# A change to a kernel

A Trainium2 kernel in raw Bass. Each change is traced through the code before it is run; then its result is given, and at the end why.

## The inputs

From the reference program:

~~~python
D_MODEL = 2048
BATCH = 1
SEQ = 256
DEPTH = 1
CHUNK = 64
N_BRANCH = 4
BRANCH_WIDTH = D_MODEL // 2
POOL_WIDTH = BRANCH_WIDTH
POOL_WINDOWS = (2, 4, 8, 16)
POOL_GROUP = POOL_WIDTH // len(POOL_WINDOWS)
SSD_INNER = BRANCH_WIDTH
SSD_HEADDIM = 64
SSD_HEADS = SSD_INNER // SSD_HEADDIM
SSD_STATE = 128
SSD_GROUPS = 4
SSD_HPG = SSD_HEADS // SSD_GROUPS
SSD_CONV = 4
SSD_CONV_DIM = SSD_INNER + 2 * SSD_GROUPS * SSD_STATE
SSD_NORM_GROUPS = SSD_GROUPS
HGRN_KDIM = 128
HGRN_HEADS = BRANCH_WIDTH // HGRN_KDIM
HGRN_VDIM = BRANCH_WIDTH // HGRN_HEADS
HGRN_KEY_WIDTH = HGRN_HEADS * HGRN_KDIM
HGRN_VAL_WIDTH = HGRN_HEADS * HGRN_VDIM
MEM_TOKENS = 256
MEM_HEADS = 4
MEM_WIDTH = BRANCH_WIDTH
MEM_HEAD_DIM = MEM_WIDTH // MEM_HEADS
IN_SPLITS = (POOL_WIDTH, SSD_INNER, SSD_CONV_DIM, SSD_HEADS,
             HGRN_KEY_WIDTH, HGRN_KEY_WIDTH, HGRN_VAL_WIDTH, HGRN_VAL_WIDTH,
             MEM_WIDTH, N_BRANCH * D_MODEL)
IN_COLS = sum(IN_SPLITS)
N_EXPERTS = 64
~~~

The reference program's inputs, by name, type and shape:

~~~text
x: float32 [1, 256, 2048]
mem: float32 [1, 256, 2048]
w_in: float32 [1, 2048, 17424]
conv_w: float32 [1, 4, 2048]
conv_b: float32 [1, 2048]
dt_bias: float32 [1, 16]
a_log: float32 [1, 16]
d_skip: float32 [1, 16]
ssd_norm: float32 [1, 1024]
pool_w: float32 [1, 4, 256, 256]
pool_scale: float32 [1, 1024]
hgrn_lb: float32 [1, 1024]
hgrn_norm: float32 [1, 128]
w_mem_kv: float32 [1, 2048, 2048]
w_branch: float32 [1, 4, 1024, 2048]
w_o: float32 [1, 2048, 2048]
ln1_g: float32 [1, 2048]
ln1_b: float32 [1, 2048]
w_router: float32 [1, 2048, 64]
router_bias: float32 [1, 64]
w_exp_gate: float32 [1, 64, 2048, 256]
w_exp_up: float32 [1, 64, 2048, 256]
w_exp_down: float32 [1, 64, 256, 2048]
w_sh_gate: float32 [1, 2048, 256]
w_sh_up: float32 [1, 2048, 256]
w_sh_down: float32 [1, 256, 2048]
ln2_g: float32 [1, 2048]
ln2_b: float32 [1, 2048]
~~~

## The kernel

This version passes the check below. Parts that the changes do not touch are left out, as marked.

~~~python
import concourse.bass as bass
from concourse import mybir
from concourse.alu_op_type import AluOpType as ALU
f32 = mybir.dt.float32
f32r = mybir.dt.float32r
i32 = mybir.dt.int32
u8 = mybir.dt.uint8
ACT = mybir.ActivationFunctionType
AX = mybir.AxisListType
P = 128
D = 2048
S = 256
TT = S // P
KT = D // P
PARTS = 4
UK, UC = 8, 256
HALVES = 9
QMEM, POOL, FGT, QRY, XS, BC, OGATE, VAL, ZG = range(HALVES)
UP = 2 * HALVES
DBLK = D // UC
UM = 12
N_X = 4
N_KV = 16
# ... lines 24 to 27 left out
N_D0 = N_S0 + 4
N_UNITS = N_D0 + 2
START = 1
RAW, SPLIT = 3, 2
E = 64
TOPK, GROUPS, TOPG = 8, 8, 4
PAIRS = E // 2
CAP = 64
ROUTED_SCALE = 2.5
MASK_SCORE = -1e4
FE = 256
ALPHA = 2.0 ** 0.25
EPS = 1e-5
LEVELS = 9
NP = 28
def build_trunk(nc, units, params, hnorm, wdt, dtb, alog, poolm, poolw, xtok, lnp, wrt, rbias, wgu, wd, out):
    base = 16512
    def at(name, kb, shape, dt=f32):
        return nc.alloc_sbuf_tensor_at(name, shape, dt, offset=base + int(kb * 1024))
# ... lines 47 to 51 left out
    ident = at("ident", 88, [P, P])
    later = at("later", 88.5, [P, P])
    upto = at("upto", 89, [P, P])
    before = at("before", 89.5, [P, P])
# ... lines 56 to 113 left out
    N_CONST = 14
# ... lines 115 to 121 left out
    htok = at("h", 144, [P, TT, D])
    lng = [at("ln1_gain", 96, [P, D]), at("ln2_gain", 64, [P, D])]
    lnb = [at("ln1_bias", 104, [P, D]), at("ln2_bias", 72, [P, D])]
    bns = at("bns", 204, [P, TT, 4, 6])
# ... lines 126 to 137 left out
    EE = [P, TT, E]
# ... lines 139 to 149 left out
    acc = at("acc", 128, [P, TT, D])
    EP = E + 4
    rank = at("rank", 205.5, [P, TT, EP])
    wgt = at("wgt", 206.25, [P, TT, EP])
    slots = at("slots", 94.75, [P, CAP])
    rounds = at("rounds", 207.25, [P, 1], i32)
    rcnt = at("rcnt", 207.3125, [P, 4])
    wgu_t = [at("wgu0", 0, [P, 4, 4, 2 * FE]), at("wgu1", 160, [P, 4, 4, 2 * FE])]
    wd_t = [at("wd0", 112, [P, 2, D]), at("wd1", 96, [P, 2, D])]
    xg = at("xg", 32, [P, KT, 2 * CAP])
    yehi = at("ye_hi", 40, [P, D], f32r)
    yelo = at("ye_lo", 48, [P, D], f32r)
    pick = at("pick", 56, [P, TT, 2, CAP])
    pickw = at("pickw", 57, [P, TT, 2, CAP])
    pickT = at("pickT", 58, [P, TT, P], f32r)
    pickwT = at("pickwT", 62, [P, TT * P])
    wslot = at("wslot", 63, [P, 1])
    eth = at("eth", 59, [P, FE])
    eact = at("eact", 60, [P, FE])
    eactT = at("eactT", 61, [P, 2, P])
    bank = [nc.alloc_psum_tensor(f"bank{b}", [P, 512], f32) for b in range(8)]
    def sem(name):
        return nc.alloc_semaphore(name)
    raw_full = [sem(f"raw_full{s}") for s in range(RAW)]
    hi_done, lo_done, unit_used = sem("hi_done"), sem("lo_done"), sem("unit_used")
# ... lines 175 to 177 left out
    NH = 8
# ... lines 179 to 209 left out
    og = {n: sem("out_" + n) for n in
         "x_in res_ok ln_in stats_ok sd_ok nrm_ok scaled_ok tr_ps hi_ok lo_ok ln_ch w_in whi_ok wlo_ok".split()}
    rt = {n: sem("router_" + n) for n in "ps sum_ok lg_ps exp_ok sel_ok rk_ps ch rounds_ok ready".split()}
    sh = {n: sem("shared_" + n) for n in "th_ok a_ok hi_ok lo_ok acc_ok ch dps".split()}
    ex = {n: sem("expert_" + n) for n in
         "gu_free wslot_ok y_split pick_ok pickw_ok ga_ps xg_act xg_dve gu_ps th_ok a_ok ch at_ps at_ok pt_ps pt_ok y_ps y_ok "
         "sc_ps acc_ok zero round_end out_ok g2".split()}
    gu_full = [sem(f"expert_gu_full{c}") for c in range(4)]
    d_full = [sem(f"expert_d_full{c}") for c in range(2)]
    VC = 35
# ... lines 220 to 225 left out
    def _(sp):
        for u in range(RAW):
            sp.dma_start(raw[u][:, :], units[u]).then_inc(raw_full[u], 16)
        sp.dma_start(wdt_raw[:, :], wdt).then_inc(dt_in, 16)
        sp.dma_start(par[:, :, :], params).then_inc(par_in, 16)
        sp.dma_start(hnw[:, 0:1], hnorm).then_inc(par_in, 16)
        sp.dma_start(dtbias[:, :], dtb).then_inc(par_in, 16)
        sp.dma_start(aneg[:, :], alog).then_inc(par_in, 16)
        with sp.Fori(1, N_UNITS // RAW) as r:
            for u in range(RAW):
                sp.wait_ge(hi_done, r * RAW + (u + 1 - RAW))
                sp.wait_ge(lo_done, r * RAW + (u + 1 - RAW))
                sp.dma_start(raw[u][:, :], units[r * RAW + u]).then_inc(raw_full[u], 16)
        def load_down(pair):
            for c in range(2):
                for j in range(2):
                    sp.dma_start(wd_t[j][:, c, :], wd[pair * 2 + j, c]).then_inc(d_full[c], 16)
        def load_pair(it, pair):
            for c in range(4):
                for j in range(2):
                    sp.wait_ge(ex["gu_free"], it * 4 + (c - 3) + START)
                    sp.dma_start(wgu_t[j][:, c, :, :], wgu[pair * 2 + j, c]).then_inc(gu_full[c], 16)
            sp.wait_ge(ex["y_ps"], it * 4 + START)
            load_down(pair)
        sp.wait_ge(sh["dps"], 8)
        sp.wait_ge(rt["rounds_ok"], 1)
        load_down(0)
        with sp.Fori(1, PAIRS) as pair:
            load_pair(pair, pair)
        n_rounds = sp.value_load(rounds[0:1, 0:1], min_val=1, max_val=4)
        with sp.If(n_rounds > 1):
            with sp.Fori(1, n_rounds) as b:
                with sp.Fori(0, PAIRS) as pair:
                    load_pair(b * PAIRS + pair, pair)
        for t in range(TT):
            for c in range(2):
                sp.wait_ge(og["scaled_ok"], 4 * TT + t * 4 + c * 2 + 2)
                sl = slice(c * 1024, (c + 1) * 1024)
                sp.dma_start(out[t * P:(t + 1) * P, sl], acc[:, t, sl]).then_inc(ex["out_ok"], 16)
        sp.wait_ge(ex["out_ok"], 32 * TT)
    started = [s[n] for n in "cv_ok cx_ps dec_ps dp_ps gs_ok kk_ok o_ps oss_ps p_ok pt_ps sc_ps vh_ok x_ok x_ps y1_ok "
                             "y_ps yh_ok yp_ps ys_ok yss_ps".split()]
# ... lines 268 to 270 left out
    def _(pool):
# ... lines 272 to 321 left out
        for t in range(TT):
            pool.dma_start(htok[:, t, :], xtok[t * P:(t + 1) * P, :]).then_inc(og["x_in"], 16)
        pool.dma_start(wrt_raw[:, :, :], wrt).then_inc(og["w_in"], 16)
        pool.dma_start(lng[0][:, :], lnp[0].partition_broadcast(P)).then_inc(og["ln_in"], 16)
        pool.dma_start(lnb[0][:, :], lnp[1].partition_broadcast(P)).then_inc(og["ln_in"], 16)
        pool.wait_ge(unit_used, N_UNITS - N_X)
        pool.dma_start(lng[1][:, :], lnp[2].partition_broadcast(P)).then_inc(ex["g2"], 16)
        pool.dma_start(lnb[1][:, :], lnp[3].partition_broadcast(P)).then_inc(ex["g2"], 16)
    @block.tensor
    def _(pe):
        pe.wait_ge(lo_done, N_X)
        pe.wait_ge(const_ok, N_CONST)
        pe.wait_ge(dt_w, 2)
# ... lines 335 to 592 left out
        pe.wait_ge(rt["rounds_ok"], 1)
        pe.wait_ge(sh["acc_ok"], 8)
        n_rounds = pe.value_load(rounds[0:1, 0:1], min_val=1, max_val=4)
        with pe.Fori(0, n_rounds) as b:
            def gather(g):
                pe.wait_ge(ex["pick_ok"], b * (PAIRS + 2) + (g + 1))
                for k4 in range(4):
                    pe.wait_ge(ex[("xg_act", "xg_dve")[k4 % 2]], b * (2 * PAIRS + 2) + (g * 2 + k4 // 2) + START)
                    for k in range(4):
                        for t in range(TT):
                            mi = nc.tensor.matmul(bank[k4 % 2][:, k * P:(k + 1) * P],
                                                  htok[:, t, (4 * k4 + k) * P:(4 * k4 + k + 1) * P],
                                                  pick[:, t, :, :].rearrange("p j s -> p (j s)"),
                                                  start=t == 0, stop=t == TT - 1)
                    mi.then_inc(ex["ga_ps"], 1)
            def scatter(i):
                for t in range(TT):
                    for c in range(4):
                        pe.wait_ge(ex["acc_ok"], b * (8 * PAIRS + 8) + i * 8 + max(0, 4 * t + c - 1) + START)
                        for j, y in enumerate((yehi, yelo)):
                            mi = nc.tensor.matmul(bank[6 + c % 2][:, :], pickT[:, t, :], y[:, c * 512:(c + 1) * 512],
                                                  start=j == 0, stop=j == 1)
                        mi.then_inc(ex["sc_ps"], 1)
            gather(0)
            with pe.Fori(0, PAIRS) as pair:
                it = b * PAIRS + pair
                pe.wait_ge(ex["xg_act"], b * (2 * PAIRS + 2) + (pair * 2 + 2) + START)
                pe.wait_ge(ex["xg_dve"], b * (2 * PAIRS + 2) + (pair * 2 + 2) + START)
                pe.wait_ge(ex["a_ok"], it + START)
                for c in range(4):
                    pe.wait_ge(gu_full[c], it * 32 + 32)
                    for k in range(4):
                        for j in range(2):
                            mi = nc.tensor.matmul(bank[3][CAP * j:CAP * j + CAP, :], xg[:, 4 * c + k, CAP * j:CAP * j + CAP],
                                                  wgu_t[j][:, c, k, :], start=c == 0 and k == 0, stop=c == 3 and k == 3)
                    mi.then_inc(ex["gu_free"], 1)
                gather(pair + 1)
                pe.wait_ge(ex["a_ok"], it + 1 + START)
                pe.wait_ge(ex["pt_ok"], it + START)
                for f in range(2):
                    mi = nc.tensor.transpose(bank[2][:, f * P:(f + 1) * P], eact[:, f * P:(f + 1) * P], ident[:, :])
                mi.then_inc(ex["at_ps"], 1)
                pe.wait_ge(ex["zero"], b * 3 + 3)
                pe.wait_ge(ex["y_split"], it * 4 + START)
                scatter(pair)
                pe.wait_ge(ex["pickw_ok"], it + 1)
                pe.wait_ge(ex["at_ok"], it + 1)
                for t in range(TT):
                    mi = nc.tensor.transpose(bank[2][:, S + t * P:S + (t + 1) * P],
                                             pickw[:, t, :, :].rearrange("p j s -> p (j s)"), ident[:, :])
                mi.then_inc(ex["pt_ps"], 1)
                for c in range(4):
                    pe.wait_ge(ex["y_split"], it * 4 + max(0, c - 1) + START)
                    for f in range(2):
                        pe.wait_ge(d_full[f], it * 32 + 32)
                        for j in range(2):
                            mi = nc.tensor.matmul(bank[4 + c % 2][CAP * j:CAP * j + CAP, :], eactT[:, f, CAP * j:CAP * j + CAP],
                                                  wd_t[j][:, f, c * 512:(c + 1) * 512], start=f == 0, stop=f == 1)
                    mi.then_inc(ex["y_ps"], 1)
            pe.wait_ge(ex["y_split"], b * (4 * PAIRS) + 4 * PAIRS + START)
            pe.wait_ge(ex["pt_ok"], b * PAIRS + PAIRS + START)
            scatter(PAIRS)
    @block.scalar
    def _(act):
# ... lines 657 to 663 left out
        def hi(n, u, count):
            act.wait_ge(raw_full[u % RAW], count)
            act.wait_ge(unit_used, n - N_X - SPLIT + 1)
            nc.scalar.activation(whi[u % SPLIT][:, :], raw[u % RAW][:, :], ACT.Copy).then_inc(hi_done, 1)
# ... lines 668 to 806 left out
        def norm_part(k):
            act.wait_ge(og["stats_ok"], k + 1)
            nc.scalar.activation(bnr[:, :, 1:2], bnr[:, :, 0:1], ACT.Sqrt).then_inc(og["sd_ok"], 1)
# ... lines 810 to 812 left out
        for k2 in range(KT // 2):
            act.wait_ge(og["tr_ps"], k2 + 1)
            nc.scalar.activation(hhi[:, 2 * k2:2 * k2 + 2, :], bank[3 + k2 % 4][:, :].rearrange("p (k t) -> p k t", k=2),
                                 ACT.Copy).then_inc(og["hi_ok"], 1)
        for n in (N_S0, N_S0 + 1):
            hi(n, n, (n // RAW + 1) * 16)
        act.wait_ge(rt["ps"], 1)
        nc.scalar.activation(rsum[:, :], bank[7][:, 0:S], ACT.Copy).then_inc(rt["sum_ok"], 1)
        for n in (N_S0 + 2, N_S0 + 3):
            hi(n, n, (n // RAW + 1) * 16)
        act.wait_ge(rt["lg_ps"], 1)
        nc.scalar.activation(score[:, :, :], bank[7][:, S:S + TT * E].rearrange("p (t e) -> p t e", t=TT), ACT.Exp,
                             scale=-1.0).then_inc(rt["exp_ok"], 1)
        hi(N_D0, N_D0, (N_D0 // RAW + 1) * 16)
        act.wait_ge(unit_used, N_D0 - 2 - N_X)
        nc.scalar.activation(sth[:, :], bank[0][:, :], ACT.Tanh, scale=0.5).then_inc(sh["th_ok"], 1)
        hi(N_D0 + 1, N_D0 + 1, ((N_D0 + 1) // RAW + 1) * 16)
        act.wait_ge(sh["a_ok"], 1)
        nc.scalar.activation(shi[:, :, :], sact[:, :].rearrange("p (c t) -> p c t", c=2), ACT.Copy).then_inc(sh["hi_ok"], 1)
        act.wait_ge(rt["rounds_ok"], 1)
        n_rounds = act.value_load(rounds[0:1, 0:1], min_val=1, max_val=4)
        with act.Fori(0, n_rounds) as b:
            def gathered(g, gu):
                act.wait_ge(ex["gu_free"], gu * 4 + START)
                for k4 in (0, 2):
                    act.wait_ge(ex["ga_ps"], b * (4 * PAIRS + 4) + (g * 4 + k4 + 1) + START)
                    nc.scalar.activation(xg[:, 4 * k4:4 * k4 + 4, :], bank[0][:, :].rearrange("p (k s) -> p k s", k=4),
                                         ACT.Copy).then_inc(ex["xg_act"], 1)
            gathered(0, b * PAIRS)
            with act.Fori(0, PAIRS) as pair:
                it = b * PAIRS + pair
                act.wait_ge(ex["gu_free"], it * 4 + 4 + START)
                nc.scalar.activation(eth[:, :], bank[3][:, 0:FE], ACT.Tanh, scale=0.5).then_inc(ex["th_ok"], 1)
                gathered(pair + 1, it + 1)
                act.wait_ge(ex["at_ps"], it + 1 + START)
                act.wait_ge(ex["y_ps"], it * 4 + START)
                nc.scalar.activation(eactT[:, :, :], bank[2][:, 0:S].rearrange("p (f s) -> p f s", f=2), ACT.Copy)\
                    .then_inc(ex["at_ok"], 1)
                act.wait_ge(ex["pt_ps"], it + 1 + START)
                act.wait_ge(ex["y_split"], it * 4 + START)
                nc.scalar.activation(pickwT[:, :], bank[2][:, S:2 * S], ACT.Copy, accum_out=wslot[:, :])\
                    .then_inc(ex["wslot_ok"], 1)
                act.wait_ge(ex["wslot_ok"], it + 1)
                act.wait_ge(ex["sc_ps"], b * (8 * PAIRS + 8) + (pair * 8 + 8))
                for c in range(4):
                    act.wait_ge(ex["y_ps"], it * 4 + (c + 1) + START)
                    nc.scalar.activation(yehi[:, c * 512:(c + 1) * 512], bank[4 + c % 2][:, :], ACT.Copy,
                                         scale=wslot[:, :]).then_inc(ex["y_ok"], 1)
        norm_part(1)
    @block.vector
    def _(dve):
        V = nc.vector
# ... lines 865 to 1126 left out
        def residual(cnt_used, cols, k):
            dve.wait_ge(unit_used, cnt_used)
            hs = htok[:, :, cols]
            V.scalar_tensor_tensor(hs, hs, ALPHA, bank[k % 3][:, :].rearrange("p (t c) -> p t c", t=TT), ALU.mult,
                                   ALU.add).then_inc(og["res_ok"], 1)
# ... lines 1132 to 1140 left out
        def lstep(ins):
            lch[0] += 1
            ins.then_inc(rt["ch"], 1)
            dve.wait_ge(rt["ch"], lch[0])
        def chunk_stats(src, c):
            for t in range(TT):
                lstep(V.bn_stats(bns[:, t, c, :], src[:, t, c * 512:(c + 1) * 512]))
        def norm_stats(k):
            for t in range(TT):
                lstep(V.bn_aggr(bna[:, t, :], bns[:, t, :, :]))
            V.tensor_scalar(bnr[:, :, 0:1], bna[:, :, 1:2], EPS, None, ALU.add).then_inc(og["stats_ok"], 1)
            dve.wait_ge(og["sd_ok"], k + 1)
            lstep(V.reciprocal(bnr[:, :, 2:3], bnr[:, :, 1:2]))
        def norm_scale(k, t, sl):
            v = (htok, acc)[k][:, t, sl]
            lstep(V.scalar_tensor_tensor(v, v, bna[:, t, 0:1], lng[k][:, sl], ALU.subtract, ALU.mult))
            V.scalar_tensor_tensor(v, v, bnr[:, t, 2:3], lnb[k][:, sl], ALU.mult, ALU.add).then_inc(og["scaled_ok"], 1)
        dve.wait_ge(og["res_ok"], 6 + START)
        for c in range(3):
            chunk_stats(htok, c)
# ... lines 1161 to 1167 left out
        chunk_stats(htok, 3)
        norm_stats(0)
        dve.wait_ge(og["ln_in"], 32)
        def h_low(k2):
            dve.wait_ge(og["hi_ok"], k2 + 1)
            sl = slice(2 * k2, 2 * k2 + 2)
            V.tensor_tensor(hlo[:, sl, :], bank[3 + k2 % 4][:, :].rearrange("p (k t) -> p k t", k=2),
                            hhi[:, sl, :].bitcast(f32), ALU.subtract).then_inc(og["lo_ok"], 1)
# ... lines 1176 to 1199 left out
        V.scalar_tensor_tensor(sact[:, :], sact[:, :], 0.5, bank[1][:, :], ALU.mult, ALU.mult).then_inc(sh["a_ok"], 1)
# ... lines 1201 to 1223 left out
        def acc_start(chunks):
            for i in chunks:
                j, t, cc = i // 4, i // 2 % 2, i % 2
                dve.wait_ge(sh["dps"], i + 1)
                sl = slice(j * 1024 + cc * 512, j * 1024 + (cc + 1) * 512)
                V.scalar_tensor_tensor(acc[:, t, sl], htok[:, t, sl], ALPHA, bank[2 + i % 5][:, :], ALU.mult, ALU.add)\
                    .then_inc(sh["acc_ok"], 1)
# ... lines 1231 to 1251 left out
        dve.wait_ge(rt["rounds_ok"], 1)
        dve.wait_ge(unit_used, N_UNITS - N_X)
        n_rounds = dve.value_load(rounds[0:1, 0:1], min_val=1, max_val=4)
        with dve.Fori(0, n_rounds) as b:
            PK = PAIRS + 2
            def choose(g):
                r = rank[:, :, bass.ds(g * 2, 2)].unsqueeze(3).broadcast_to([P, TT, 2, CAP])
                sl = slots[:, :].unsqueeze(1).unsqueeze(1).broadcast_to([P, TT, 2, CAP])
                V.tensor_tensor(pick[:, :, :, :], sl, r, ALU.is_equal).then_inc(ex["pick_ok"], 1)
            def gathered(g, used):
                dve.wait_ge(ex["gu_free"], used * 4 + START)
                for k4 in (1, 3):
                    dve.wait_ge(ex["ga_ps"], b * (4 * PAIRS + 4) + (g * 4 + k4 + 1) + START)
                    V.tensor_copy(xg[:, 4 * k4:4 * k4 + 4, :], bank[1][:, :].rearrange("p (k s) -> p k s", k=4))\
                        .then_inc(ex["xg_dve"], 1)
            def add_out(i):
                for t in range(TT):
                    for c in range(4):
                        dve.wait_ge(ex["sc_ps"], b * (8 * PAIRS + 8) + (i * 8 + 4 * t + c + 1))
                        a = acc[:, t, c * 512:(c + 1) * 512]
                        V.tensor_tensor(a, a, bank[6 + c % 2][:, :], ALU.add).then_inc(ex["acc_ok"], 1)
            dve.wait_ge(ex["ga_ps"], b * (4 * PAIRS + 4) + START)
            choose(0)
            gathered(0, b * PAIRS)
            choose(1)
            V.memset(yehi[:, :].bitcast(f32), 0.0).then_inc(ex["zero"], 1)
            V.memset(yelo[:, :].bitcast(f32), 0.0).then_inc(ex["zero"], 1)
            V.memset(pickT[:, :, :].bitcast(f32), 0.0).then_inc(ex["zero"], 1)
            with dve.Fori(0, PAIRS) as pair:
                it = b * PAIRS + pair
                dve.wait_ge(ex["th_ok"], it + 1)
                dve.wait_ge(ex["at_ps"], it + START)
                V.scalar_tensor_tensor(eact[:, :], eth[:, :], 1.0, bank[3][:, 0:FE], ALU.add, ALU.mult).then_inc(ex["ch"], 1)
                dve.wait_ge(ex["ch"], it + 1)
                V.scalar_tensor_tensor(eact[:, :], eact[:, :], 0.5, bank[3][:, FE:2 * FE], ALU.mult, ALU.mult)\
                    .then_inc(ex["a_ok"], 1)
                dve.wait_ge(ex["pt_ps"], it + START)
                r = rank[:, :, bass.ds(pair * 2, 2)].unsqueeze(3).broadcast_to([P, TT, 2, CAP])
                sl = slots[:, :].unsqueeze(1).unsqueeze(1).broadcast_to([P, TT, 2, CAP])
                V.tensor_tensor(pickw[:, :, :, :], sl, r, ALU.is_equal).then_inc(ex["round_end"], 1)
                dve.wait_ge(ex["round_end"], b * (PAIRS + 1) + (pair + 1))
                V.tensor_tensor(pickw[:, :, :, :], pickw[:, :, :, :],
                                wgt[:, :, bass.ds(pair * 2, 2)].unsqueeze(3).broadcast_to([P, TT, 2, CAP]), ALU.mult)\
                    .then_inc(ex["pickw_ok"], 1)
                gathered(pair + 1, it + 1)
                choose(pair + 2)
                dve.wait_ge(ex["acc_ok"], b * (8 * PAIRS + 8) + pair * 8 + START)
                add_out(pair)
                dve.wait_ge(ex["wslot_ok"], it + 1)
                V.tensor_scalar(pickT[:, :, :], bank[2][:, S:2 * S].rearrange("p (t s) -> p t s", t=TT), 0.0, None,
                                ALU.is_gt).then_inc(ex["pt_ok"], 1)
                for c in range(4):
                    dve.wait_ge(ex["y_ok"], it * 4 + (c + 1) + START)
                    sl = slice(c * 512, (c + 1) * 512)
                    V.scalar_tensor_tensor(yelo[:, sl], bank[4 + c % 2][:, :], wslot[:, :], yehi[:, sl].bitcast(f32),
                                           ALU.mult, ALU.subtract).then_inc(ex["y_split"], 1)
            dve.wait_ge(ex["acc_ok"], b * (8 * PAIRS + 8) + 8 * PAIRS + START)
            add_out(PAIRS)
            dve.wait_ge(ex["pick_ok"], b * PK + PK)
            dve.wait_ge(ex["pickw_ok"], b * PAIRS + PAIRS)
            dve.wait_ge(ex["sc_ps"], b * (8 * PAIRS + 8) + (8 * PAIRS + 8))
            V.tensor_scalar(rank[:, :, :], rank[:, :, :], float(CAP), None, ALU.subtract).then_inc(ex["round_end"], 1)
            dve.wait_ge(ex["round_end"], b * (PAIRS + 1) + (PAIRS + 1))
            dve.wait_ge(ex["acc_ok"], b * (8 * PAIRS + 8) + (8 * PAIRS + 8) + START)
        dve.wait_ge(ex["g2"], 32)
        for c in range(4):
            chunk_stats(acc, c)
# ... lines 1319 to 1323 left out
def _unit(w):
    return w.reshape(UK, P, UC).transpose(1, 0, 2).reshape(P, UK * UC)
def _columns(w):
    return [_unit(w[k:k + UK * P]) for k in range(0, w.shape[0], UK * P)]
def kernel(**inputs):
# ... lines 1329 to 1333 left out
    W = PARTS * UC
# ... lines 1335 to 1377 left out
    arrays = {
# ... lines 1379 to 1382 left out
        "dtb": np.broadcast_to(np.tile(v["dt_bias"][0], TT), (P, TT * 16)),
        "alog": np.broadcast_to(np.tile(v["a_log"][0], TT), (P, TT * 16)),
# ... lines 1385 to 1395 left out
    handles = [nc.dram_tensor(k, a.shape, mybir.dt.from_np(a.dtype), kind="ExternalInput").ap() for k, a in arrays.items()]
    out = nc.dram_tensor("out", (S, D), f32, kind="ExternalOutput").ap()
# ... lines 1398 to 1401 left out
~~~

## The check

Each version is built for the chip and then run in the instruction-level simulator with its race detector on. The run must end, and the outputs must be finite and agree with the reference within bounds. A version can fail by a data race, a semaphore race, a deadlock, NaN or inf, wrong values, a read of memory that it has not written, or a refusal by the build. The simulator fills memory that was never written with NaN and refuses most reads of bytes that still belong to an earlier tile. The race detector takes semaphore waits and drains, with what follows from them, as order. Queue order serves between TensorE's matmuls and transposes, except in the row-tile case below; on another engine it does not order a compute instruction's write after an earlier compute instruction's read, whatever the distance. It also counts as data races, when nothing orders them, two engines on one PSUM bank and 32-partition quadrant, reads included; two matmuls from different row tiles of one tiling mode into one bank and quadrant; and two Pool instructions in which different Q7 cores both read or both write the same 16 partitions, the cores being counted from each operand's start partition. A wait on an engine's compute instruction covers its earlier compute instructions. Most reads of SBUF or PSUM bytes last written under another tensor's name are refused, padding included.

## Change 1, to the kernel above

~~~diff
--- before.py
+++ after.py
@@ -40,6 +40,8 @@
 EPS = 1e-5
 LEVELS = 9
 NP = 28
+QUADS = PAIRS // 2
+Q4 = 4 * CAP
 def build_trunk(nc, units, params, hnorm, wdt, dtb, alog, poolm, poolw, xtok, lnp, wrt, rbias, wgu, wd, out):
     base = 16512
     def at(name, kb, shape, dt=f32):
@@ -120,8 +122,8 @@
     macc = at("macc", 200, [P, 2 * S])
     mtmp = at("mtmp", 202, [P, 2 * S])
     htok = at("h", 144, [P, TT, D])
-    lng = [at("ln1_gain", 96, [P, D]), at("ln2_gain", 64, [P, D])]
-    lnb = [at("ln1_bias", 104, [P, D]), at("ln2_bias", 72, [P, D])]
+    lng = [at("ln1_gain", 96, [P, D]), at("ln2_gain", 0, [P, D])]
+    lnb = [at("ln1_bias", 104, [P, D]), at("ln2_bias", 8, [P, D])]
     bns = at("bns", 204, [P, TT, 4, 6])
     bna = at("bna", 204.25, [P, TT, 2])
     bnr = at("bnr", 204.5, [P, TT, 4])
@@ -147,8 +149,10 @@
     wsum = at("wsum", 111.5, [P, TT, 2])
     rbias_t = at("router_bias", 95.25, [P, E])
     glt = at("group_before", 95, [P, GROUPS, GROUPS])
-    acc = at("acc", 128, [P, TT, D])
-    EP = E + 4
+    acc = [at("acc0", 32, [P, D]), at("acc1", 192, [P, D])]
+    tok_hi = at("h_tok_hi", 128, [P, TT, D], f32r)
+    tok_lo = at("h_tok_lo", 144, [P, TT, D], f32r)
+    EP = E + 8
     rank = at("rank", 205.5, [P, TT, EP])
     wgt = at("wgt", 206.25, [P, TT, EP])
     slots = at("slots", 94.75, [P, CAP])
@@ -156,17 +160,17 @@
     rcnt = at("rcnt", 207.3125, [P, 4])
     wgu_t = [at("wgu0", 0, [P, 4, 4, 2 * FE]), at("wgu1", 160, [P, 4, 4, 2 * FE])]
     wd_t = [at("wd0", 112, [P, 2, D]), at("wd1", 96, [P, 2, D])]
-    xg = at("xg", 32, [P, KT, 2 * CAP])
-    yehi = at("ye_hi", 40, [P, D], f32r)
-    yelo = at("ye_lo", 48, [P, D], f32r)
-    pick = at("pick", 56, [P, TT, 2, CAP])
-    pickw = at("pickw", 57, [P, TT, 2, CAP])
-    pickT = at("pickT", 58, [P, TT, P], f32r)
-    pickwT = at("pickwT", 62, [P, TT * P])
-    wslot = at("wslot", 63, [P, 1])
-    eth = at("eth", 59, [P, FE])
-    eact = at("eact", 60, [P, FE])
-    eactT = at("eactT", 61, [P, 2, P])
+    xg = [at(f"xg{j}", 40 + 16 * j, [P, KT, Q4]) for j in range(2)]
+    yehi = at("ye_hi", 72, [P, D], f32r)
+    yelo = at("ye_lo", 80, [P, D], f32r)
+    pick = at("pick", 200, [P, TT, 4, CAP], f32r)
+    pickw = at("pickw", 202, [P, TT, 2, CAP])
+    pickT = at("pickT", 203, [P, TT, P], f32r)
+    eth = at("eth", 90.5, [P, FE])
+    eact = at("eact", 91.5, [P, FE])
+    eactT = at("eactT", 92.5, [P, 2, P])
+    pickwT = at("pickwT", 93.5, [P, TT * P])
+    wslot = at("wslot", 207.5, [P, 1])
     bank = [nc.alloc_psum_tensor(f"bank{b}", [P, 512], f32) for b in range(8)]
     def sem(name):
         return nc.alloc_semaphore(name)
@@ -210,6 +214,7 @@
     og = {n: sem("out_" + n) for n in
          "x_in res_ok ln_in stats_ok sd_ok nrm_ok scaled_ok tr_ps hi_ok lo_ok ln_ch w_in whi_ok wlo_ok".split()}
     rt = {n: sem("router_" + n) for n in "ps sum_ok lg_ps exp_ok sel_ok rk_ps ch rounds_ok ready".split()}
+    tk = {n: sem("tokens_" + n) for n in "alpha_ok hi_ok lo_ok".split()}
     sh = {n: sem("shared_" + n) for n in "th_ok a_ok hi_ok lo_ok acc_ok ch dps".split()}
     ex = {n: sem("expert_" + n) for n in
          "gu_free wslot_ok y_split pick_ok pickw_ok ga_ps xg_act xg_dve gu_ps th_ok a_ok ch at_ps at_ok pt_ps pt_ok y_ps y_ok "
@@ -257,11 +262,14 @@
             with sp.Fori(1, n_rounds) as b:
                 with sp.Fori(0, PAIRS) as pair:
                     load_pair(b * PAIRS + pair, pair)
+        sp.wait_ge(ex["gu_free"], n_rounds * (4 * PAIRS) + START)
+        sp.dma_start(lng[1][:, :], lnp[2].partition_broadcast(P)).then_inc(ex["g2"], 16)
+        sp.dma_start(lnb[1][:, :], lnp[3].partition_broadcast(P)).then_inc(ex["g2"], 16)
         for t in range(TT):
             for c in range(2):
                 sp.wait_ge(og["scaled_ok"], 4 * TT + t * 4 + c * 2 + 2)
                 sl = slice(c * 1024, (c + 1) * 1024)
-                sp.dma_start(out[t * P:(t + 1) * P, sl], acc[:, t, sl]).then_inc(ex["out_ok"], 16)
+                sp.dma_start(out[t * P:(t + 1) * P, sl], acc[t][:, sl]).then_inc(ex["out_ok"], 16)
         sp.wait_ge(ex["out_ok"], 32 * TT)
     started = [s[n] for n in "cv_ok cx_ps dec_ps dp_ps gs_ok kk_ok o_ps oss_ps p_ok pt_ps sc_ps vh_ok x_ok x_ps y1_ok "
                              "y_ps yh_ok yp_ps ys_ok yss_ps".split()]
@@ -324,9 +332,11 @@
         pool.dma_start(wrt_raw[:, :, :], wrt).then_inc(og["w_in"], 16)
         pool.dma_start(lng[0][:, :], lnp[0].partition_broadcast(P)).then_inc(og["ln_in"], 16)
         pool.dma_start(lnb[0][:, :], lnp[1].partition_broadcast(P)).then_inc(og["ln_in"], 16)
-        pool.wait_ge(unit_used, N_UNITS - N_X)
-        pool.dma_start(lng[1][:, :], lnp[2].partition_broadcast(P)).then_inc(ex["g2"], 16)
-        pool.dma_start(lnb[1][:, :], lnp[3].partition_broadcast(P)).then_inc(ex["g2"], 16)
+        for t in range(TT):
+            pool.wait_ge(tk["alpha_ok"], TT)
+            pool.wait_ge(tk["hi_ok"], t + 1)
+            nc.gpsimd.tensor_tensor(tok_lo[:, t, :], htok[:, t, :], tok_hi[:, t, :].bitcast(f32), ALU.subtract)\
+                .then_inc(tk["lo_ok"], 1)
     @block.tensor
     def _(pe):
         pe.wait_ge(lo_done, N_X)
@@ -594,64 +604,79 @@
         pe.wait_ge(sh["acc_ok"], 8)
         n_rounds = pe.value_load(rounds[0:1, 0:1], min_val=1, max_val=4)
         with pe.Fori(0, n_rounds) as b:
-            def gather(g):
-                pe.wait_ge(ex["pick_ok"], b * (PAIRS + 2) + (g + 1))
-                for k4 in range(4):
-                    pe.wait_ge(ex[("xg_act", "xg_dve")[k4 % 2]], b * (2 * PAIRS + 2) + (g * 2 + k4 // 2) + START)
-                    for k in range(4):
-                        for t in range(TT):
-                            mi = nc.tensor.matmul(bank[k4 % 2][:, k * P:(k + 1) * P],
-                                                  htok[:, t, (4 * k4 + k) * P:(4 * k4 + k + 1) * P],
-                                                  pick[:, t, :, :].rearrange("p j s -> p (j s)"),
-                                                  start=t == 0, stop=t == TT - 1)
-                    mi.then_inc(ex["ga_ps"], 1)
-            def scatter(i):
-                for t in range(TT):
+            pe.wait_ge(tk["lo_ok"], TT)
+            def gather_block(i, j, before):
+                pe.wait_ge(ex[("xg_act", "xg_dve")[j % 2]], b * (2 * PAIRS + 4) + before + START)
+                for k in range(2):
+                    o = bank[j % 2][:, k * Q4:(k + 1) * Q4]
+                    sl = slice((2 * i + k) * P, (2 * i + k + 1) * P)
+                    for t in range(TT):
+                        for x, h in enumerate((tok_hi, tok_lo)):
+                            mi = nc.tensor.matmul(o, h[:, t, sl], pick[:, t, :, :].rearrange("p j s -> p (j s)"),
+                                                  start=t == 0 and x == 0, stop=t == TT - 1 and x == 1)
+                mi.then_inc(ex["ga_ps"], 1)
+            def scatter(i, chunks):
+                for j in chunks:
+                    t, c = j // 4, j % 4
+                    pe.wait_ge(ex["acc_ok"], b * (8 * PAIRS + 8) + i * 8 + max(0, j - 1) + START)
+                    for x, y in enumerate((yehi, yelo)):
+                        mi = nc.tensor.matmul(bank[6 + c % 2][:, :], pickT[:, t, :], y[:, c * 512:(c + 1) * 512],
+                                              start=x == 0, stop=x == 1)
+                    mi.then_inc(ex["sc_ps"], 1)
+            pe.wait_ge(ex["pick_ok"], b * (QUADS + 2) + 1)
+            for j in range(8):
+                gather_block(j, j, j // 2)
+            with pe.Fori(0, PAIRS // 4) as four:
+                for u in range(4):
+                    pair = four * 4 + u
+                    it = b * PAIRS + pair
+                    buf, half = xg[u // 2], u % 2
+                    if half == 0:
+                        pe.wait_ge(ex["xg_act"], b * (2 * PAIRS + 4) + (pair * 2 + 4) + START)
+                        pe.wait_ge(ex["xg_dve"], b * (2 * PAIRS + 4) + (pair * 2 + 4) + START)
+                        pe.wait_ge(ex["pick_ok"], b * (QUADS + 2) + (four * 2 + (u // 2 + 2)))
+                    pe.wait_ge(ex["a_ok"], it + START)
                     for c in range(4):
-                        pe.wait_ge(ex["acc_ok"], b * (8 * PAIRS + 8) + i * 8 + max(0, 4 * t + c - 1) + START)
-                        for j, y in enumerate((yehi, yelo)):
-                            mi = nc.tensor.matmul(bank[6 + c % 2][:, :], pickT[:, t, :], y[:, c * 512:(c + 1) * 512],
-                                                  start=j == 0, stop=j == 1)
-                        mi.then_inc(ex["sc_ps"], 1)
-            gather(0)
-            with pe.Fori(0, PAIRS) as pair:
-                it = b * PAIRS + pair
-                pe.wait_ge(ex["xg_act"], b * (2 * PAIRS + 2) + (pair * 2 + 2) + START)
-                pe.wait_ge(ex["xg_dve"], b * (2 * PAIRS + 2) + (pair * 2 + 2) + START)
-                pe.wait_ge(ex["a_ok"], it + START)
-                for c in range(4):
-                    pe.wait_ge(gu_full[c], it * 32 + 32)
-                    for k in range(4):
-                        for j in range(2):
-                            mi = nc.tensor.matmul(bank[3][CAP * j:CAP * j + CAP, :], xg[:, 4 * c + k, CAP * j:CAP * j + CAP],
-                                                  wgu_t[j][:, c, k, :], start=c == 0 and k == 0, stop=c == 3 and k == 3)
-                    mi.then_inc(ex["gu_free"], 1)
-                gather(pair + 1)
-                pe.wait_ge(ex["a_ok"], it + 1 + START)
-                pe.wait_ge(ex["pt_ok"], it + START)
-                for f in range(2):
-                    mi = nc.tensor.transpose(bank[2][:, f * P:(f + 1) * P], eact[:, f * P:(f + 1) * P], ident[:, :])
-                mi.then_inc(ex["at_ps"], 1)
-                pe.wait_ge(ex["zero"], b * 3 + 3)
-                pe.wait_ge(ex["y_split"], it * 4 + START)
-                scatter(pair)
-                pe.wait_ge(ex["pickw_ok"], it + 1)
-                pe.wait_ge(ex["at_ok"], it + 1)
-                for t in range(TT):
-                    mi = nc.tensor.transpose(bank[2][:, S + t * P:S + (t + 1) * P],
-                                             pickw[:, t, :, :].rearrange("p j s -> p (j s)"), ident[:, :])
-                mi.then_inc(ex["pt_ps"], 1)
-                for c in range(4):
-                    pe.wait_ge(ex["y_split"], it * 4 + max(0, c - 1) + START)
+                        pe.wait_ge(gu_full[c], it * 32 + 32)
+                        for k in range(4):
+                            for j in range(2):
+                                mi = nc.tensor.matmul(bank[3][CAP * j:CAP * j + CAP, :],
+                                                      buf[:, 4 * c + k, CAP * (2 * half + j):CAP * (2 * half + j + 1)],
+                                                      wgu_t[j][:, c, k, :], start=c == 0 and k == 0, stop=c == 3 and k == 3)
+                        mi.then_inc(ex["gu_free"], 1)
+                    pe.wait_ge(ex["zero"], b * 3 + 3)
+                    pe.wait_ge(ex["y_split"], it * 4 + START)
+                    pe.wait_ge(ex["pt_ok"], it + START)
+                    for j in range(3):
+                        gather_block(4 * half + j, j, pair * 2 + (4 + j // 2))
+                        scatter(pair, (2 * j, 2 * j + 1))
+                    pe.wait_ge(ex["a_ok"], it + 1 + START)
                     for f in range(2):
-                        pe.wait_ge(d_full[f], it * 32 + 32)
-                        for j in range(2):
-                            mi = nc.tensor.matmul(bank[4 + c % 2][CAP * j:CAP * j + CAP, :], eactT[:, f, CAP * j:CAP * j + CAP],
-                                                  wd_t[j][:, f, c * 512:(c + 1) * 512], start=f == 0, stop=f == 1)
-                    mi.then_inc(ex["y_ps"], 1)
+                        mi = nc.tensor.transpose(bank[2][:, f * P:(f + 1) * P], eact[:, f * P:(f + 1) * P], ident[:, :])
+                    mi.then_inc(ex["at_ps"], 1)
+                    gather_block(4 * half + 3, 3, pair * 2 + 5)
+                    scatter(pair, (6, 7))
+                    pe.wait_ge(ex["at_ok"], it + 1)
+                    pe.wait_ge(ex["pickw_ok"], b * (PAIRS + 1) + (pair + 1))
+                    for t in range(TT):
+                        mi = nc.tensor.transpose(bank[2][:, S + t * P:S + (t + 1) * P],
+                                                 pickw[:, t, :, :].rearrange("p j s -> p (j s)"), ident[:, :])
+                    mi.then_inc(ex["pt_ps"], 1)
+                    for c in range(4):
+                        if c == 2:
+                            pe.wait_ge(ex["xg_act"], b * (2 * PAIRS + 4) + (pair * 2 + 6) + START)
+                        if c == 3:
+                            pe.wait_ge(ex["xg_dve"], b * (2 * PAIRS + 4) + (pair * 2 + 6) + START)
+                        for f in range(2):
+                            pe.wait_ge(d_full[f], it * 32 + 32)
+                            for j in range(2):
+                                mi = nc.tensor.matmul(bank[(4, 5, 0, 1)[c]][CAP * j:CAP * j + CAP, :],
+                                                      eactT[:, f, CAP * j:CAP * j + CAP],
+                                                      wd_t[j][:, f, c * 512:(c + 1) * 512], start=f == 0, stop=f == 1)
+                        mi.then_inc(ex["y_ps"], 1)
             pe.wait_ge(ex["y_split"], b * (4 * PAIRS) + 4 * PAIRS + START)
             pe.wait_ge(ex["pt_ok"], b * PAIRS + PAIRS + START)
-            scatter(PAIRS)
+            scatter(PAIRS, range(8))
     @block.scalar
     def _(act):
         for n in range(N_X):
@@ -818,6 +843,8 @@
             hi(n, n, (n // RAW + 1) * 16)
         act.wait_ge(rt["ps"], 1)
         nc.scalar.activation(rsum[:, :], bank[7][:, 0:S], ACT.Copy).then_inc(rt["sum_ok"], 1)
+        act.wait_ge(og["scaled_ok"], 4 * TT)
+        nc.scalar.activation(acc[1][:, :], htok[:, 1, :], ACT.Copy, scale=ALPHA).then_inc(tk["alpha_ok"], 1)
         for n in (N_S0 + 2, N_S0 + 3):
             hi(n, n, (n // RAW + 1) * 16)
         act.wait_ge(rt["lg_ps"], 1)
@@ -826,38 +853,46 @@
         hi(N_D0, N_D0, (N_D0 // RAW + 1) * 16)
         act.wait_ge(unit_used, N_D0 - 2 - N_X)
         nc.scalar.activation(sth[:, :], bank[0][:, :], ACT.Tanh, scale=0.5).then_inc(sh["th_ok"], 1)
+        act.wait_ge(lo_done, N_D0)
+        nc.scalar.activation(acc[0][:, :], htok[:, 0, :], ACT.Copy, scale=ALPHA).then_inc(tk["alpha_ok"], 1)
         hi(N_D0 + 1, N_D0 + 1, ((N_D0 + 1) // RAW + 1) * 16)
         act.wait_ge(sh["a_ok"], 1)
         nc.scalar.activation(shi[:, :, :], sact[:, :].rearrange("p (c t) -> p c t", c=2), ACT.Copy).then_inc(sh["hi_ok"], 1)
+        act.wait_ge(unit_used, N_D0 - N_X)
+        for t in range(TT):
+            nc.scalar.activation(tok_hi[:, t, :], htok[:, t, :], ACT.Copy).then_inc(tk["hi_ok"], 1)
         act.wait_ge(rt["rounds_ok"], 1)
         n_rounds = act.value_load(rounds[0:1, 0:1], min_val=1, max_val=4)
         with act.Fori(0, n_rounds) as b:
-            def gathered(g, gu):
-                act.wait_ge(ex["gu_free"], gu * 4 + START)
-                for k4 in (0, 2):
-                    act.wait_ge(ex["ga_ps"], b * (4 * PAIRS + 4) + (g * 4 + k4 + 1) + START)
-                    nc.scalar.activation(xg[:, 4 * k4:4 * k4 + 4, :], bank[0][:, :].rearrange("p (k s) -> p k s", k=4),
-                                         ACT.Copy).then_inc(ex["xg_act"], 1)
-            gathered(0, b * PAIRS)
-            with act.Fori(0, PAIRS) as pair:
-                it = b * PAIRS + pair
-                act.wait_ge(ex["gu_free"], it * 4 + 4 + START)
-                nc.scalar.activation(eth[:, :], bank[3][:, 0:FE], ACT.Tanh, scale=0.5).then_inc(ex["th_ok"], 1)
-                gathered(pair + 1, it + 1)
-                act.wait_ge(ex["at_ps"], it + 1 + START)
-                act.wait_ge(ex["y_ps"], it * 4 + START)
-                nc.scalar.activation(eactT[:, :, :], bank[2][:, 0:S].rearrange("p (f s) -> p f s", f=2), ACT.Copy)\
-                    .then_inc(ex["at_ok"], 1)
-                act.wait_ge(ex["pt_ps"], it + 1 + START)
-                act.wait_ge(ex["y_split"], it * 4 + START)
-                nc.scalar.activation(pickwT[:, :], bank[2][:, S:2 * S], ACT.Copy, accum_out=wslot[:, :])\
-                    .then_inc(ex["wslot_ok"], 1)
-                act.wait_ge(ex["wslot_ok"], it + 1)
-                act.wait_ge(ex["sc_ps"], b * (8 * PAIRS + 8) + (pair * 8 + 8))
-                for c in range(4):
-                    act.wait_ge(ex["y_ps"], it * 4 + (c + 1) + START)
-                    nc.scalar.activation(yehi[:, c * 512:(c + 1) * 512], bank[4 + c % 2][:, :], ACT.Copy,
-                                         scale=wslot[:, :]).then_inc(ex["y_ok"], 1)
+            def gathered(buf, i, before):
+                act.wait_ge(ex["ga_ps"], b * (4 * PAIRS + 8) + before + 1 + START)
+                nc.scalar.activation(xg[buf][:, 2 * i:2 * i + 2, :], bank[0][:, :].rearrange("p (k s) -> p k s", k=2),
+                                     ACT.Copy).then_inc(ex["xg_act"], 1)
+            for j in range(0, 8, 2):
+                gathered(0, j, j)
+            with act.Fori(0, PAIRS // 4) as four:
+                for u in range(4):
+                    pair = four * 4 + u
+                    it = b * PAIRS + pair
+                    buf, half = 1 - u // 2, u % 2
+                    act.wait_ge(ex["gu_free"], it * 4 + 4 + START)
+                    nc.scalar.activation(eth[:, :], bank[3][:, 0:FE], ACT.Tanh, scale=0.5).then_inc(ex["th_ok"], 1)
+                    for j in (0, 2):
+                        gathered(buf, 4 * half + j, pair * 4 + (8 + j))
+                    act.wait_ge(ex["at_ps"], it + 1 + START)
+                    act.wait_ge(ex["y_ps"], it * 4 + START)
+                    nc.scalar.activation(eactT[:, :, :], bank[2][:, 0:S].rearrange("p (f s) -> p f s", f=2), ACT.Copy)\
+                        .then_inc(ex["at_ok"], 1)
+                    act.wait_ge(ex["pt_ps"], it + 1 + START)
+                    act.wait_ge(ex["y_split"], it * 4 + START)
+                    nc.scalar.activation(pickwT[:, :], bank[2][:, S:2 * S], ACT.Copy, accum_out=wslot[:, :])\
+                        .then_inc(ex["wslot_ok"], 1)
+                    act.wait_ge(ex["wslot_ok"], it + 1)
+                    act.wait_ge(ex["sc_ps"], b * (8 * PAIRS + 8) + (pair * 8 + 8))
+                    for c in range(4):
+                        act.wait_ge(ex["y_ps"], it * 4 + (c + 1) + START)
+                        nc.scalar.activation(yehi[:, c * 512:(c + 1) * 512], bank[(4, 5, 0, 1)[c]][:, :], ACT.Copy,
+                                             scale=wslot[:, :]).then_inc(ex["y_ok"], 1)
         norm_part(1)
     @block.vector
     def _(dve):
@@ -1144,7 +1179,7 @@
             dve.wait_ge(rt["ch"], lch[0])
         def chunk_stats(src, c):
             for t in range(TT):
-                lstep(V.bn_stats(bns[:, t, c, :], src[:, t, c * 512:(c + 1) * 512]))
+                lstep(V.bn_stats(bns[:, t, c, :], src[t][:, c * 512:(c + 1) * 512]))
         def norm_stats(k):
             for t in range(TT):
                 lstep(V.bn_aggr(bna[:, t, :], bns[:, t, :, :]))
@@ -1152,12 +1187,12 @@
             dve.wait_ge(og["sd_ok"], k + 1)
             lstep(V.reciprocal(bnr[:, :, 2:3], bnr[:, :, 1:2]))
         def norm_scale(k, t, sl):
-            v = (htok, acc)[k][:, t, sl]
+            v = (htok[:, t, :], acc[t])[k][:, sl]
             lstep(V.scalar_tensor_tensor(v, v, bna[:, t, 0:1], lng[k][:, sl], ALU.subtract, ALU.mult))
             V.scalar_tensor_tensor(v, v, bnr[:, t, 2:3], lnb[k][:, sl], ALU.mult, ALU.add).then_inc(og["scaled_ok"], 1)
         dve.wait_ge(og["res_ok"], 6 + START)
         for c in range(3):
-            chunk_stats(htok, c)
+            chunk_stats([htok[:, t, :] for t in range(TT)], c)
         dve.wait_ge(og["whi_ok"], 1)
         V.tensor_tensor(wrt_st[:, :, E:2 * E], wrt_raw[:, :, :], wrt_st[:, :, 0:E].bitcast(f32), ALU.subtract)\
             .then_inc(og["wlo_ok"], 1)
@@ -1165,7 +1200,7 @@
         for k in range(6, 8):
             residual(N_O0 + 2 * k + 2 - N_X, slice(k * UC, (k + 1) * UC), k)
         dve.wait_ge(og["res_ok"], DBLK + START)
-        chunk_stats(htok, 3)
+        chunk_stats([htok[:, t, :] for t in range(TT)], 3)
         norm_stats(0)
         dve.wait_ge(og["ln_in"], 32)
         def h_low(k2):
@@ -1226,8 +1261,8 @@
                 j, t, cc = i // 4, i // 2 % 2, i % 2
                 dve.wait_ge(sh["dps"], i + 1)
                 sl = slice(j * 1024 + cc * 512, j * 1024 + (cc + 1) * 512)
-                V.scalar_tensor_tensor(acc[:, t, sl], htok[:, t, sl], ALPHA, bank[2 + i % 5][:, :], ALU.mult, ALU.add)\
-                    .then_inc(sh["acc_ok"], 1)
+                dve.wait_ge(tk["alpha_ok"], TT)
+                V.tensor_tensor(acc[t][:, sl], acc[t][:, sl], bank[2 + i % 5][:, :], ALU.add).then_inc(sh["acc_ok"], 1)
         dve.wait_ge(rt["ps"], 1)
         acc_start(range(4))
         dve.wait_ge(rt["sel_ok"], 1)
@@ -1253,65 +1288,72 @@
         dve.wait_ge(unit_used, N_UNITS - N_X)
         n_rounds = dve.value_load(rounds[0:1, 0:1], min_val=1, max_val=4)
         with dve.Fori(0, n_rounds) as b:
-            PK = PAIRS + 2
             def choose(g):
+                r = rank[:, :, bass.ds(g * 4, 4)].unsqueeze(3).broadcast_to([P, TT, 4, CAP])
+                sl = slots[:, :].unsqueeze(1).unsqueeze(1).broadcast_to([P, TT, 4, CAP])
+                V.tensor_tensor(pick[:, :, :, :], sl, r, ALU.is_equal).then_inc(ex["pick_ok"], 1)
+            def weigh(g):
                 r = rank[:, :, bass.ds(g * 2, 2)].unsqueeze(3).broadcast_to([P, TT, 2, CAP])
+                w = wgt[:, :, bass.ds(g * 2, 2)].unsqueeze(3).broadcast_to([P, TT, 2, CAP])
                 sl = slots[:, :].unsqueeze(1).unsqueeze(1).broadcast_to([P, TT, 2, CAP])
-                V.tensor_tensor(pick[:, :, :, :], sl, r, ALU.is_equal).then_inc(ex["pick_ok"], 1)
-            def gathered(g, used):
-                dve.wait_ge(ex["gu_free"], used * 4 + START)
-                for k4 in (1, 3):
-                    dve.wait_ge(ex["ga_ps"], b * (4 * PAIRS + 4) + (g * 4 + k4 + 1) + START)
-                    V.tensor_copy(xg[:, 4 * k4:4 * k4 + 4, :], bank[1][:, :].rearrange("p (k s) -> p k s", k=4))\
-                        .then_inc(ex["xg_dve"], 1)
-            def add_out(i):
-                for t in range(TT):
-                    for c in range(4):
-                        dve.wait_ge(ex["sc_ps"], b * (8 * PAIRS + 8) + (i * 8 + 4 * t + c + 1))
-                        a = acc[:, t, c * 512:(c + 1) * 512]
-                        V.tensor_tensor(a, a, bank[6 + c % 2][:, :], ALU.add).then_inc(ex["acc_ok"], 1)
-            dve.wait_ge(ex["ga_ps"], b * (4 * PAIRS + 4) + START)
+                V.tensor_tensor(pickw[:, :, :, :], sl, r, ALU.is_equal).then_inc(ex["round_end"], 1)
+                dve.wait_ge(ex["round_end"], b * (PAIRS + 2) + (g + 1))
+                V.tensor_tensor(pickw[:, :, :, :], pickw[:, :, :, :], w, ALU.mult).then_inc(ex["pickw_ok"], 1)
+            def gathered(buf, i, before):
+                dve.wait_ge(ex["ga_ps"], b * (4 * PAIRS + 8) + before + 1 + START)
+                V.tensor_copy(xg[buf][:, 2 * i:2 * i + 2, :], bank[1][:, :].rearrange("p (k s) -> p k s", k=2))\
+                    .then_inc(ex["xg_dve"], 1)
+            def add_out(i, chunks):
+                for j in chunks:
+                    t, c = j // 4, j % 4
+                    dve.wait_ge(ex["sc_ps"], b * (8 * PAIRS + 8) + (i * 8 + j + 1))
+                    a = acc[t][:, c * 512:(c + 1) * 512]
+                    V.tensor_tensor(a, a, bank[6 + c % 2][:, :], ALU.add).then_inc(ex["acc_ok"], 1)
+            dve.wait_ge(ex["ga_ps"], b * (4 * PAIRS + 8) + START)
             choose(0)
-            gathered(0, b * PAIRS)
-            choose(1)
+            dve.wait_ge(ex["pt_ps"], b * PAIRS + START)
+            weigh(0)
             V.memset(yehi[:, :].bitcast(f32), 0.0).then_inc(ex["zero"], 1)
             V.memset(yelo[:, :].bitcast(f32), 0.0).then_inc(ex["zero"], 1)
             V.memset(pickT[:, :, :].bitcast(f32), 0.0).then_inc(ex["zero"], 1)
-            with dve.Fori(0, PAIRS) as pair:
-                it = b * PAIRS + pair
-                dve.wait_ge(ex["th_ok"], it + 1)
-                dve.wait_ge(ex["at_ps"], it + START)
-                V.scalar_tensor_tensor(eact[:, :], eth[:, :], 1.0, bank[3][:, 0:FE], ALU.add, ALU.mult).then_inc(ex["ch"], 1)
-                dve.wait_ge(ex["ch"], it + 1)
-                V.scalar_tensor_tensor(eact[:, :], eact[:, :], 0.5, bank[3][:, FE:2 * FE], ALU.mult, ALU.mult)\
-                    .then_inc(ex["a_ok"], 1)
-                dve.wait_ge(ex["pt_ps"], it + START)
-                r = rank[:, :, bass.ds(pair * 2, 2)].unsqueeze(3).broadcast_to([P, TT, 2, CAP])
-                sl = slots[:, :].unsqueeze(1).unsqueeze(1).broadcast_to([P, TT, 2, CAP])
-                V.tensor_tensor(pickw[:, :, :, :], sl, r, ALU.is_equal).then_inc(ex["round_end"], 1)
-                dve.wait_ge(ex["round_end"], b * (PAIRS + 1) + (pair + 1))
-                V.tensor_tensor(pickw[:, :, :, :], pickw[:, :, :, :],
-                                wgt[:, :, bass.ds(pair * 2, 2)].unsqueeze(3).broadcast_to([P, TT, 2, CAP]), ALU.mult)\
-                    .then_inc(ex["pickw_ok"], 1)
-                gathered(pair + 1, it + 1)
-                choose(pair + 2)
-                dve.wait_ge(ex["acc_ok"], b * (8 * PAIRS + 8) + pair * 8 + START)
-                add_out(pair)
-                dve.wait_ge(ex["wslot_ok"], it + 1)
-                V.tensor_scalar(pickT[:, :, :], bank[2][:, S:2 * S].rearrange("p (t s) -> p t s", t=TT), 0.0, None,
-                                ALU.is_gt).then_inc(ex["pt_ok"], 1)
-                for c in range(4):
-                    dve.wait_ge(ex["y_ok"], it * 4 + (c + 1) + START)
-                    sl = slice(c * 512, (c + 1) * 512)
-                    V.scalar_tensor_tensor(yelo[:, sl], bank[4 + c % 2][:, :], wslot[:, :], yehi[:, sl].bitcast(f32),
-                                           ALU.mult, ALU.subtract).then_inc(ex["y_split"], 1)
+            for j in range(1, 8, 2):
+                gathered(0, j, j)
+            choose(1)
+            with dve.Fori(0, PAIRS // 4) as four:
+                for u in range(4):
+                    pair = four * 4 + u
+                    it = b * PAIRS + pair
+                    buf, half = 1 - u // 2, u % 2
+                    dve.wait_ge(ex["th_ok"], it + 1)
+                    dve.wait_ge(ex["at_ps"], it + START)
+                    V.scalar_tensor_tensor(eact[:, :], eth[:, :], 1.0, bank[3][:, 0:FE], ALU.add, ALU.mult)\
+                        .then_inc(ex["ch"], 1)
+                    dve.wait_ge(ex["ch"], it + 1)
+                    V.scalar_tensor_tensor(eact[:, :], eact[:, :], 0.5, bank[3][:, FE:2 * FE], ALU.mult, ALU.mult)\
+                        .then_inc(ex["a_ok"], 1)
+                    dve.wait_ge(ex["acc_ok"], b * (8 * PAIRS + 8) + pair * 8 + START)
+                    add_out(pair, (0, 1))
+                    gathered(buf, 4 * half + 1, pair * 4 + 9)
+                    add_out(pair, (2, 3, 4, 5))
+                    gathered(buf, 4 * half + 3, pair * 4 + 11)
+                    add_out(pair, (6, 7))
+                    dve.wait_ge(ex["wslot_ok"], it + 1)
+                    V.tensor_scalar(pickT[:, :, :], bank[2][:, S:2 * S].rearrange("p (t s) -> p t s", t=TT), 0.0, None,
+                                    ALU.is_gt).then_inc(ex["pt_ok"], 1)
+                    for c in range(4):
+                        dve.wait_ge(ex["y_ok"], it * 4 + (c + 1) + START)
+                        sl = slice(c * 512, (c + 1) * 512)
+                        V.scalar_tensor_tensor(yelo[:, sl], bank[(4, 5, 0, 1)[c]][:, :], wslot[:, :],
+                                               yehi[:, sl].bitcast(f32), ALU.mult, ALU.subtract).then_inc(ex["y_split"], 1)
+                    weigh(pair + 1)
+                    if half == 1:
+                        choose(four * 2 + (u // 2 + 2))
             dve.wait_ge(ex["acc_ok"], b * (8 * PAIRS + 8) + 8 * PAIRS + START)
-            add_out(PAIRS)
-            dve.wait_ge(ex["pick_ok"], b * PK + PK)
-            dve.wait_ge(ex["pickw_ok"], b * PAIRS + PAIRS)
-            dve.wait_ge(ex["sc_ps"], b * (8 * PAIRS + 8) + (8 * PAIRS + 8))
+            add_out(PAIRS, range(8))
+            dve.wait_ge(ex["pick_ok"], b * (QUADS + 2) + (QUADS + 2))
+            dve.wait_ge(ex["pickw_ok"], b * (PAIRS + 1) + (PAIRS + 1))
             V.tensor_scalar(rank[:, :, :], rank[:, :, :], float(CAP), None, ALU.subtract).then_inc(ex["round_end"], 1)
-            dve.wait_ge(ex["round_end"], b * (PAIRS + 1) + (PAIRS + 1))
+            dve.wait_ge(ex["round_end"], b * (PAIRS + 2) + (PAIRS + 2))
             dve.wait_ge(ex["acc_ok"], b * (8 * PAIRS + 8) + (8 * PAIRS + 8) + START)
         dve.wait_ge(ex["g2"], 32)
         for c in range(4):
~~~

### Trace

1. The diff, hunk by hunk.
 - Constants: `QUADS` = 16, `Q4` = 256.
 - `lng[1]`, `lnb[1]` move to 0 and 8 KiB.
 - `acc` becomes two 8 KiB tensors at 32 and 192; `tok_hi` at 128, `tok_lo` at 144 (over `h`); `EP` = 72.
 - Two `xg` buffers at 40 and 56; `yehi`, `yelo`, `pick`, `pickw`, `pickT`, `eth`, `eact`, `eactT`, `pickwT`, `wslot` move.
 - New semaphores `tk`.
 - SP: loads the second norm's parameters after the experts; stores `acc[t]`.
 - Pool: those loads go; it computes `tok_lo`.
 - PE: gathers four experts at a time, in blocks mixed with scatter; y chunks go to banks 4, 5, 0, 1.
 - ACT: `acc = ALPHA*h`, `tok_hi`, the new `gathered` order.
 - DVE: list-style `acc`, `acc_start` as an add, `choose` by four, `weigh` one pair ahead, removed waits.

2. Space. `xg[j]` is 16·256·4 = 16 KiB: 40–56 and 56–72. `yehi` 72–80, `yelo` 80–88, `ident` at 88. `eth` 90.5, `eact` 91.5, `eactT` 92.5, `pickwT` 93.5–94.5, `slots` 94.75. `pick` is 2·4·64·4 = 2 KiB, 200–202; `pickw` 202–203; `pickT` 203–204; `bns` 204. `rank` is 576 B, ending at 206.0625; `wgt` ends at 206.8125; `rounds` 207.25. `wslot` ends at 16512 + 212480 + 4 = 228996 B, under 229376. Printed tensors in use together do not overlap, apart from `tok_lo` on `h`. Tensors in the omitted allocations cannot be checked.

3. Does ACT overwrite live bytes with `acc[0]` at 32? Where `raw`, `whi` and `wlo` lie is left out. If a raw slot is there, `act.wait_ge(lo_done, N_D0)` says units 0..N_D0−1 are split; SP's loop fills slots 0..2 in threes, so unit N_D0−1 is slot 0's last. `acc[1]` at 192 waits on `rt["ps"]` and `scaled_ok` 8, after LN1. Nothing printed contradicts either place.

4. Can the new ACT waits block? Before `lo_done` N_D0, ACT has issued `hi` for units through N_D0 and posted `th_ok`. DVE's low half of unit N_D0−1 needs those only, as far as printed. `unit_used` N_D0−N_X is already implied by `a_ok`, which reads the up product in bank 1. `acc_start` waits on `alpha_ok` 2; both increments precede `sh["hi_ok"]`, which the down product needs. No cycle.

5. `tok_lo[:, t]` is written over `htok[:, t]`. Do any readers of `htok` remain? Alpha copies: `wait_ge(tk["alpha_ok"], TT)`. The `tok_hi` copy: `hi_ok` t+1. PE's transposes: ACT waited on every `tr_ps` before. `acc_start` no longer reads `htok`. The subtraction is in place, element for element, with no PSUM operand, all from partition 0, so each Q7 core keeps its partitions, as the Trainium skill's GPSIMD engine reference maps them. PE waits on `lo_ok` 2, so the tensor is written under its own name. `tok_hi` at 128 follows the last gate/up unit; the old `acc` waited on `dps`, slightly later. Whether another reader lies there is left out.

6. Counts per round. `ga_ps`: 8 + 4·32 = 136 = `4*PAIRS+8`. `xg_act` and `xg_dve`: 4 + 64 = 68. `pick_ok`: 2 + 16 = 18. `pickw_ok`: 1 + 32 = 33. `round_end`: 33 + 1 = 34. `sc_ps`, `acc_ok`: 264. All match the multipliers of `b`.

7. Blocks by hand. Prologue j=0..7 fill i=0..7 of `xg[0]`; j=2 waits `xg_act` 1, j=3 `xg_dve` 1. Pair 0: the gu products wait 4 and 4 and read `xg[0]`; gathers take `choose(1)` (pick_ok 2) into `xg[1]`, ACT counts 9 and 11, DVE 10 and 12. Pair 2: waits 8 and 8, reads `xg[1]`, pick_ok 3 is `choose(2)`, made after pair 1. Pair 4: waits 12, reads `xg[0]`, filled in pairs 2 and 3. Pair 31: gathers the pad quad 16 into `xg[0]`; the final `choose` is g=17, columns 68..71, inside 72.

8. Is `pick` overwritten during a gather? `choose` after an odd pair follows `gathered(..., pair*4 + 11)`, which waits for block 3, the last reader. In the prologue, `gathered(0, 7, 7)` does the same. `choose(0)` of the next round waits on all earlier `ga_ps`.

9. DVE's removed `gu_free` wait: its `xg` write waits on a `ga_ps` posted after the gu matmuls on PE; the Trainium skill's TensorE page has matmuls completing in program order. ACT keeps its own `gu_free` wait.

10. Banks 0 and 1 now serve gathers and y. Does y chunk 2 hit a reader? It waits `xg_act` pair·2+6, both ACT copies of this pair; chunk 3 waits `xg_dve` pair·2+6. The next pair's gather waits `y_split` it·4, so ACT's and DVE's reads of y are done. Between rounds PE waits `y_split` 128. The four chunks use four banks, so the dropped `y_split` wait per chunk is unnecessary. DVE reads a chunk after `y_ok`, when ACT is on another bank.

11. Bank 2: the `at` transposes wait `pt_ok` it, `pt` waits `at_ok`, and DVE reads after `wslot_ok`. Bank 3 waits `a_ok` it. Banks 6 and 7: chunk j waits `acc_ok` i·8+j−1, the drain of chunk j−2. Readers and writers take turns.

12. Could one pair deadlock? PE: block 0, scatter 0,1, block 1, scatter 2,3. DVE: eact, add 0,1, block 1, add 2..5, block 3, add 6,7. Block 2 needs ACT's block 0 copy; scatter 4,5 needs adds 2,3, available; block 3 needs DVE's block 1, done; scatter 6,7 needs adds 4,5. `at_ok` needs ACT past block 2. `pickw_ok` pair+1 was posted by `weigh(pair)` earlier. Every wait is fed.

13. `weigh(pair + 1)` overwrites `pickw` after DVE's `wslot_ok` wait, hence after `pt_ps`. At round start it waits `pt_ps` b·32. The final `weigh(32)` reads `rank` and `wgt` columns 64..65. Was `wgt`'s pad written? Earlier `wgt` was read to column 63 only; `rank` was already read through 67. The writer of `wgt` is left out; the tensor already had width `EP`. This remains an open read, and its result is unused.

14. `yehi`, `yelo`, `pickT` are cleared after the previous round's `sc_ps` 264, which `add_out(PAIRS, range(8))` waited for; `zero` b·3+3 gates scatter. The dropped end-of-round `sc_ps` wait is covered there too. `rank` is shifted after `pick_ok` 18 and `pickw_ok` 33.

15. Values and legality: gather operands are f32r on both sides; high plus low keeps the token and `pick` is 0 or 1. In one bank the k=0 group ends before k=1's start clears bits, so no sum is lost. Expert `2*half + j` matches `rank` column order 4g+2·half+j.

16. Tail: SP waits `gu_free` 128·n_rounds + 1, so `wgu0` is finished with before the gain and bias land at 0..16; DVE waits `g2` 32. `chunk_stats` and `norm_scale` take `acc[t]`, and the stores follow `scaled_ok`.

17. Weighing: the riskiest new sharing is banks 0 and 1, closed by `xg_act`/`xg_dve` pair·2+6 and `y_split` it·4. No printed line fails. What remains is the unseen `wgt` padding (a read of unwritten memory) and unseen neighbours of the moved tensors. A pass is the likelier forecast.

Verdict before the run: it passes the check (chance of passing: 72 in 100).

### Result

The version passed the check. It also gave the right result on a Trainium2 chip.

## Why change 1 passed

A near version failed with a data race:

~~~text
PsumBankConflict: PSUM bank conflict (core 0): Activation READ(bank2) and the earlier PE WRITE(bank2) both use PSUM bank 2, partitions 0-31, and nothing orders them: the earlier instruction is PE instruction #10483 and engine Activation is only synchronized with PE instructions through #10481.
Prior Instruction I-4948 :  PE Matmult out=[dt.float32@bank2_set+384:[[512, 128], [1, 128]]] in=[dt.float32@ident_58_set:[[128, 128], [1, 128]], dt.float32@pickw_181_set+128:[[256, 128], [1, 128]]] start_tensor_calc=True stop_tensor_calc=True is_transpose=True tile_size=(128, 128) tile_position=(0, 0)  update:S[expert_pt_ps]++1
[cut]
~~~

From that version to this one:

~~~diff
--- before.py
+++ after.py
@@ -655,4 +655,7 @@
                         mi = nc.tensor.transpose(bank[2][:, f * P:(f + 1) * P], eact[:, f * P:(f + 1) * P], ident[:, :])
                     mi.then_inc(ex["at_ps"], 1)
+                    gather_block(4 * half + 3, 3, pair * 2 + 5)
+                    scatter(pair, (6, 7))
+                    pe.wait_ge(ex["at_ok"], it + 1)
                     pe.wait_ge(ex["pickw_ok"], b * (PAIRS + 1) + (pair + 1))
                     for t in range(TT):
@@ -660,7 +663,4 @@
                                                  pickw[:, t, :, :].rearrange("p j s -> p (j s)"), ident[:, :])
                     mi.then_inc(ex["pt_ps"], 1)
-                    gather_block(4 * half + 3, 3, pair * 2 + 5)
-                    scatter(pair, (6, 7))
-                    pe.wait_ge(ex["at_ok"], it + 1)
                     for c in range(4):
                         if c == 2:
~~~

The easiest break was bank 2, written by two sets of two PE transposes and read by ACT within one pair. ACT copies `bank[2][:, 0:S]` into `eactT` after `at_ps`; PE then transposes `pickw` into `bank[2][:, S:2 * S]`. The columns are disjoint, but the bank and quadrants are shared. `pe.wait_ge(ex["at_ok"], it + 1)` ahead of the `pickw` transposes makes PE wait for ACT's copy.

In the near version that wait stood after `pt_ps`, behind the last gather block and `scatter(pair, (6, 7))`. The message's prior instruction writes `bank2_set+384` (S + P, so t=1) and updates `expert_pt_ps`. ACT was synchronized only through PE #10481, while this write is #10483. The message prints only "Activation READ(bank2)", but by the code the reader is the `eactT` copy: it waits for `at_ps` and the previous pair's `y_ps`, not for `pt_ps`, while ACT's other read of bank 2 in the expert loop waits for `pt_ps`, which #10483 itself raises.

Moving the wait forward, together with the gather and scatter, removes the overlap. The kernel before the change had the same wait in front of these transposes. The rule comes from the check and the message, and the Trainium skill's PSUM page agrees: two engines on one bank and quadrant collide even at disjoint columns, reads included. The near version on a chip: not run.

The trace in hindsight. The forecast was right. Step 11 decided it with "pt waits `at_ok`", the ordering the near version lacked; step 12 showed that this wait is fed. Step 17 ranked banks 0 and 1 as the riskiest sharing, while the near failure was in bank 2; steps 10 and 11 closed both. Steps 3, 4 and 5 leaned partly on left-out lines (what lies at 32 and 128 KiB, bank 1's writer), and step 13 left the writer of `wgt`'s padding open. The pass settles these as far as the simulator checks them: no unwritten read or overlap was reported. The chip run separately gave the right result.

To carry over. When PE work is reordered to fill a wait, check that every transpose into a PSUM bank still follows the wait for the other engine's read of that bank, even where the columns are disjoint.
